# A change to a kernel

A Trainium2 kernel in raw Bass. Each change is traced through the code before it is run; then its result is given, and at the end why.

## The inputs

From the reference program:

~~~python
D_MODEL = 1024
BATCH = 1
SEQ = 512
DEPTH = 1
HEAD_DIM = 64
N_ATTN_HEADS = 8
ATTN_WIDTH = N_ATTN_HEADS * HEAD_DIM
N_CONV_GROUPS = 8
CONV_WIDTH = D_MODEL - ATTN_WIDTH
CONV_K = 3
IN_WIDTH = 3 * ATTN_WIDTH + 3 * CONV_WIDTH
DILATED_BRANCHES = ((128, 1), (512, 4), (2048, 16))
MAX_HALF = max(w // 2 for w, _ in DILATED_BRANCHES)
Q_BLOCK = 128
N_EXPERTS = 32
TOP_K = 4
D_FF = D_MODEL
SWIGLU_ALPHA = 1.702
SWIGLU_LIMIT = 7.0
EXPERT_BLOCK = 256
RMS_EPS = 1e-5
NEG_INF = -1e30
kernel_name = "hybrid_dilated_attn_shortconv_moe_encoder"
_drawn_inputs = setup_inputs
def setup_inputs(seed: int = 0) -> dict:
    key = jax.random.key(seed)
    ks = jax.random.split(key, 16)
    f32 = jnp.float32
    def gain(k, n):
        return jnp.ones((DEPTH, n), f32) + 0.02 * jax.random.normal(k, (DEPTH, n), f32)
    return {
        "x": jax.random.normal(ks[0], (BATCH, SEQ, D_MODEL), f32),
        "mix_norm_g": gain(ks[1], D_MODEL),
        "w_in": jax.random.normal(ks[2], (DEPTH, D_MODEL, IN_WIDTH), f32) * D_MODEL ** -0.5,
        "conv_w": jax.random.normal(ks[3], (DEPTH, CONV_K, CONV_WIDTH), f32) * CONV_K ** -0.5,
        "attn_out_norm_g": gain(ks[4], ATTN_WIDTH),
        "conv_out_norm_g": gain(ks[5], CONV_WIDTH),
        "w_out": jax.random.normal(ks[6], (DEPTH, D_MODEL, D_MODEL), f32) * D_MODEL ** -0.5,
        "ffn_norm_g": gain(ks[7], D_MODEL),
        "w_router": jax.random.normal(ks[8], (DEPTH, D_MODEL, N_EXPERTS), f32) * D_MODEL ** -0.5,
        "b_router": 0.01 * jax.random.normal(ks[9], (DEPTH, N_EXPERTS), f32),
        "w_gate_up": jax.random.normal(ks[10], (DEPTH, N_EXPERTS, D_MODEL, 2 * D_FF), f32) * D_MODEL ** -0.5,
        "b_gate_up": 0.01 * jax.random.normal(ks[11], (DEPTH, N_EXPERTS, 2 * D_FF), f32),
        "w_down": jax.random.normal(ks[12], (DEPTH, N_EXPERTS, D_FF, D_MODEL), f32) * D_FF ** -0.5,
        "b_down": 0.01 * jax.random.normal(ks[13], (DEPTH, N_EXPERTS, D_MODEL), f32),
        "final_norm_g": jnp.ones((D_MODEL,), f32) + 0.02 * jax.random.normal(ks[14], (D_MODEL,), f32),
    }
def setup_inputs(seed=0):
    import zlib
    import numpy as np
    out = dict(_drawn_inputs(seed))
    spreads = {}
    factors = {'b_gate_up': 8.0, 'b_down': 8.0, 'final_norm_g': 2.873}
    for name, (base, spread) in spreads.items():
        noise = np.random.default_rng([zlib.crc32(name.encode()), seed]).standard_normal(out[name].shape)
        drawn = base * np.exp(spread * noise) if base else spread * noise
        out[name] = __import__('jax').numpy.asarray(drawn.astype(out[name].dtype))
    for name, factor in factors.items():
        out[name] = (out[name] * factor).astype(out[name].dtype)
    return out
~~~

## The kernel

This version passes the check below. Parts that the changes do not touch are left out, as marked.

~~~python
from contextlib import ExitStack
import math
import concourse.bass as bass
from concourse import mybir
P = 128
F32 = mybir.dt.float32
F32R = mybir.dt.float32r
I32 = mybir.dt.int32
U32 = mybir.dt.uint32
ALU = mybir.AluOpType
ACT = mybir.ActivationFunctionType
AX = mybir.AxisListType
SEQ, D_MODEL = 512, 1024
TT = SEQ // P
KD = D_MODEL // P
HEADS, HEAD_DIM = 8, 64
AW = HEADS * HEAD_DIM
CW = D_MODEL - AW
NA, NC_ = AW // P, CW // P
BRANCHES = ((128, 1), (512, 4), (2048, 16))
E, TOPK = 32, 4
D_FF = D_MODEL
EPS = 1e-5
# ... lines 24 to 30 stand in the diff
ROWS = E * SEQ
NONE = 65535
MASKED = -1e30
def front_chunks():
# ... lines 35 to 43 left out
def build(nc, x, mix_norm_g, w_in, conv_w, attn_out_norm_g, conv_out_norm_g, w_out, ffn_norm_g,
          w_router, b_router, w_gate_up, b_gate_up, w_down, b_down, final_norm_g, out):
    chunks = front_chunks()
    N_IN = len(chunks)
    N_FRONT = N_IN + D_MODEL // (2 * P)
    tiles_of = [TT if c[0] == "v" else 2 for c in chunks]
# ... lines 50 to 56 stand in the diff
    def sem(name):
        return ctx.enter_context(nc.semaphore(name))
    def overlay(offset, *tensors):
        with ExitStack() as c:
            if offset:
                c.enter_context(nc.sbuf_tensor(f"before_{tensors[0][0]}", [P, offset // 4], F32))
            got = [c.enter_context(nc.sbuf_tensor(n, s, d)) for n, s, d in tensors]
        return got if len(got) > 1 else got[0]
    with ctx:
        raw01 = sb("raw01", [P, RAW_FRONT, CHUNK])
        hi01 = sb("hi01", [P, SPLIT_FRONT, CHUNK], F32R)
        lo01 = sb("lo01", [P, SPLIT_FRONT, CHUNK], F32R)
# ... lines 69 to 77 left out
        ss_f, std_f, rstd_f = (stats[:, 52 + TT * i:56 + TT * i] for i in range(3))
# ... lines 79 to 88 left out
        scatter_list = sb("scatter_list", [P, 4], U32)
        extra_sb = sb("extra_sb", [P, 1], I32)
        g_ffn_row = sb("g_ffn_row", [P, D_MODEL])
        w_r = sb("w_r", [P, KD, E])
        b_r = sb("b_r", [P, E])
        K, W = 1024, 896
        merged = overlay(0, ("merged", [P, KD, SEQ], F32))
        x_scaled = overlay(0, ("x_scaled", [P, TT, D_MODEL], F32))
        xnT_hi, xnT_lo = overlay(16 * K, ("xnT_hi", [P, KD, SEQ], F32R), ("xnT_lo", [P, KD, SEQ], F32R))
        qk_hi, qk_lo = overlay(48 * K, ("qk_hi", [P, 2, 2, SEQ], F32R), ("qk_lo", [P, 2, 2, SEQ], F32R))
        v_hi, v_lo = overlay(64 * K, ("v_hi", [P, TT, AW], F32R), ("v_lo", [P, TT, AW], F32R))
        x_sb = overlay(64 * K, ("x_sb", [P, TT, D_MODEL], F32))
        probs, pT_hi, pT_lo = overlay(80 * K, ("probs", [P, TT, SEQ], F32), ("pT_hi", [P, TT, SEQ], F32R),
                                      ("pT_lo", [P, TT, SEQ], F32R))
        diff, step4, step16, seen, seen_b, seen_c = overlay(
            80 * K, ("diff", [P, W], I32), ("step4", [P, W], I32), ("step16", [P, W], I32),
            ("seen", [P, W], F32), ("seen_b", [P, W], F32), ("seen_c", [P, W], F32))
        absd, log_m, bias_h, gb_sb, gc_sb, u_sb, z_sb, sq_sb, tap = overlay(
            104 * K, ("absd", [P, W], F32), ("log_m", [P, W], F32), ("bias_h", [P, W], F32),
            ("gb_sb", [P, SEQ], F32), ("gc_sb", [P, SEQ], F32), ("u_sb", [P, 2, SEQ], F32),
            ("z_sb", [P, SEQ + 2], F32), ("sq_sb", [P, 2, SEQ], F32), ("tap", [P, SEQ], F32))
        mT_hi, mT_lo = overlay(16 * K, ("mT_hi", [P, KD, SEQ], F32R), ("mT_lo", [P, KD, SEQ], F32R))
        x1 = overlay(48 * K, ("x1", [P, TT, D_MODEL], F32))
        x1T = overlay(64 * K, ("x1T", [P, KD, SEQ], F32))
        xn = overlay(32 * K, ("xn", [P, TT, D_MODEL], F32))
        b_raw_gu = overlay(80 * K, ("b_raw_gu", [2 * E, 2 * D_FF], F32))
        sq_x1, b_raw_dn = overlay(126 * K, ("sq_x1", [P, D_MODEL], F32), ("b_raw_dn", [2 * E, D_FF], F32))
        pick, iota_n = overlay(28 * K, ("pick", [P, TT, P], F32), ("iota_n", [P, P], F32))
        (logits, top_v, top_i, top_f, gexp, gsum, ex_e, chosen, chosen_p, mask, rank, dest_f, dest, entry,
         iota_e, base_e, tok_i, before, cnt_f, empty) = overlay(
            88 * K, ("logits", [P, TT, E], F32), ("top_v", [P, TT, 8], F32), ("top_i", [P, TT, 8], U32),
            ("top_f", [P, TT, TOPK], F32), ("gexp", [P, TT, TOPK], F32), ("gsum", [P, 2, TT], F32),
            ("ex_e", [P, TT, TOPK], F32), ("chosen", [P, TT, TOPK, E], F32),
            ("chosen_p", [P, TT, TOPK, E], F32), ("mask", [P, TT, E], F32), ("rank", [P, TT, E], F32),
            ("dest_f", [P, TT * TOPK], F32), ("dest", [P, TT * TOPK], U32),
# ... lines 124 to 129 stand in the diff
            ("aT_hi", [P, KD, P], F32R), ("aT_lo", [P, KD, P], F32R))
        x_got, gate_in, lin_in, sig_in = overlay(
            32 * K, ("x_got", [P, D_MODEL], F32), ("gate_in", [P, D_FF], F32),
            ("lin_in", [P, D_FF], F32), ("sig_in", [P, D_FF], F32))
        y_out = overlay(64 * K, ("y_out", [P, D_MODEL], F32))
        b_hl, raw2 = overlay(98 * K, ("b_hl", [2 * E, 3 * D_FF], F32R), ("raw2", [P, 2, CHUNK], F32))
        g_fin_row = overlay(80 * K, ("g_fin_row", [P, D_MODEL], F32))
# ... lines 137 to 160 left out
        mix_ready, mix_taken = sem("mix_ready"), sem("mix_taken")
        x1_turned, x1T_act_ready, x1T_dve_ready = sem("x1_turned"), sem("x1T_act_ready"), sem("x1T_dve_ready")
        router_ready = sem("router_ready")
        ss_1_ready, var_1_ready, std_1_ready, rstd_1_ready = (
# ... lines 165 to 171 stand in the diff
        entry_made, entry_ready = sem("entry_made"), sem("entry_ready")
        extra_ready = sem("extra_ready")
        lists_emptied, lists_ready = sem("lists_emptied"), sem("lists_ready")
        b_loaded, b_hi_ready, b_ready = sem("b_loaded"), sem("b_hi_ready"), sem("b_ready")
        w_loaded = [sem(f"w_loaded{i}") for i in range(RAW)]
# ... lines 177 to 181 left out
        sel_dn_ready, sel_dn_used = sem("sel_dn_ready"), sem("sel_dn_used")
        gu_clamped, sig_ready = sem("gu_clamped"), sem("sig_ready")
        lin_gated, act_ready = sem("lin_gated"), sem("act_ready")
        act_turned, aT_hi_ready, aT_lo_ready = sem("act_turned"), sem("aT_hi_ready"), sem("aT_lo_ready")
# ... lines 186 to 202 stand in the diff
            return j * JOB + (2 * GU_CHUNKS + i)
        def last_dn_chunk(j, i):
            return (j * JOB) + (GU_CHUNKS + i)
        GU0 = [i for i in range(GU_CHUNKS)]
# ... lines 207 to 209 left out
        assert JOB % RAW == 0 and JOB % SPLIT == 0
# ... lines 211 to 214 left out
        def fixed(eng, value):
            return value if isinstance(value, int) else eng.snap(eng.to_reg(value))
# ... lines 217 to 222 left out
        def jobs_end(eng):
            eng.wait_ge(extra_ready, 1)
            extra = eng.value_load(extra_sb[0:1, 0:1], min_val=0, max_val=TT - 1)
            return eng.snap(extra * E + E)
        def wait_used(eng, s):
            if s < N_IN:
                eng.wait_ge(proj_ready, first_tile[s + 1])
            elif (s - N_IN) % 2 == 0:
                eng.wait_ge(mix_half_used, (s - N_IN) // 2 + 1)
            else:
                eng.wait_ge(mix_ready, 2 * TT * ((s - N_IN) // 2 + 1))
        def wait_split_slot(eng, m):
            if m == 0:
# ... lines 236 to 243 stand in the diff
            for t in range(TT):
                sp.dma_start(x_sb[:, t, :], x[0, t * P:(t + 1) * P, :]).then_inc(x_loaded[t], 16)
            w_in_v = w_in[0].rearrange("(k p) n -> p k n", p=P)
            for s in range(N_FRONT):
                if s >= RAW_FRONT:
                    sp.wait_ge(front_hi, s - RAW_FRONT + 1)
                    sp.wait_ge(front_lo, s - RAW_FRONT + 1)
                slot = raw01[:, s % RAW_FRONT, :]
                for n in range(2):
# ... lines 253 to 256 left out
                    else:
                        c = 2 * (s - N_IN) + n
                        src, dst = w_out[0, c * P:(c + 1) * P, :], slot[:, n * D_MODEL:(n + 1) * D_MODEL]
                    sp.dma_start(dst, src).then_inc(front_loaded[s % RAW_FRONT], 16)
            def load_gu(e, i, m, slot_no):
                wait_slot(m, slot_no)
                sp.dma_start(raw_slot(slot_no % RAW), w_gate_up[0, e, i * P:(i + 1) * P, :])\
                  .then_inc(w_loaded[slot_no % RAW], 16)
            def load_dn(e, i, m, slot_no):
                wait_slot(m, slot_no)
                sp.dma_start(raw_slot(slot_no % RAW).rearrange("p (i n) -> p i n", i=2),
                             w_down[0, e, 2 * i * P:2 * (i + 1) * P, :].rearrange("(i p) n -> p i n", p=P))\
                  .then_inc(w_loaded[slot_no % RAW], 16)
            def wait_slot(m, slot_no):
                if not isinstance(m, int) or m >= RAW:
                    sp.wait_ge(w_hi_ready, m - (RAW - 1))
                    sp.wait_ge(w_lo_ready, m - (RAW - 1))
                elif m < RAW_FRONT:
                    s = N_IN + m
                    sp.wait_ge(front_hi, s + 1)
                    sp.wait_ge(front_lo, s + 1)
                elif m == RAW_FRONT:
                    sp.wait_ge(conv_ready, NC_)
                    sp.wait_ge(sq_attn_summed, NA)
                    sp.wait_ge(sq_conv_summed, NC_)
                    sp.wait_ge(scores_taken, HEADS * TT)
            def job(j):
                e, before_e = fixed(sp, expert(j)), fixed(sp, expert(j - 1))
# ... lines 285 to 291 left out
            end = jobs_end(sp)
            with sp.Fori(2, end) as j:
                job(j)
            for i in range(DN_CHUNKS):
                load_dn(E - 1, i, last_dn_chunk(end - 1, i), DN_LAST[i])
            sp.wait_ge(b_ready, 1)
            sp.dma_start(g_fin_row[:, :], final_norm_g.partition_broadcast(P)).then_inc(g_fin_loaded, 16)
            stored, used = fixed(sp, end * 16), fixed(sp, end * JOB)
            sp.wait_ge(y_stored, stored)
# ... lines 301 to 315 stand in the diff
            steps = 0
            def made(ins):
                nonlocal steps
                steps += 1
                ins.then_inc(pool_step, 1)
                pool.wait_ge(pool_step, steps)
            pool.iota(diff[:, :], pattern=[[-1, W]], base=(TT - 1) * P, channel_multiplier=1).then_inc(consts_made, 1)
# ... lines 323 to 325 left out
            pool.affine_select(out=ident[:, :], in_=ident[:, :], compare_op=ALU.not_equal, fill=1.0, base=0,
                               pattern=[[-1, P]], channel_multiplier=1).then_inc(consts_made, 1)
            pool.memset(ones[:, :], 1.0).then_inc(consts_made, 1)
            pool.memset(z_sb[:, :], 0.0).then_inc(consts_made, 1)
            made(pool.memset(sel_all[:, :], 0.0))
            for half in range(2):
                made(pool.affine_select(out=sel_all[:, :], in_=sel_all[:, :], compare_op=ALU.not_equal, fill=1.0,
                                        base=-half * E, pattern=[[-1, E]], channel_multiplier=1))
# ... lines 334 to 346 left out
            made(pool.tensor_scalar(seen[:, :], absd[:, :], float(half[0]), None, ALU.is_le))
            for step, reach in ((step4, half[1]), (step16, half[2])):
                made(pool.tensor_scalar(seen_b[:, :], step[:, :], 0, None, ALU.is_equal))
                made(pool.tensor_scalar(seen_c[:, :], absd[:, :], float(reach), None, ALU.is_le))
                made(pool.tensor_tensor(seen_b[:, :], seen_b[:, :], seen_c[:, :], ALU.mult))
                made(pool.tensor_tensor(seen[:, :], seen[:, :], seen_b[:, :], ALU.add))
            inv = HEAD_DIM ** 0.5
            made(pool.tensor_scalar(log_m[:, :], seen[:, :], 0.0, MASKED, ALU.is_equal, ALU.mult))
            for m in range(2, len(BRANCHES) + 1):
                made(pool.tensor_scalar(seen_b[:, :], seen[:, :], float(m), math.log(m) * inv,
                                        ALU.is_equal, ALU.mult))
                made(pool.tensor_tensor(log_m[:, :], log_m[:, :], seen_b[:, :], ALU.add))
            def bias(h):
# ... lines 360 to 362 left out
                made(pool.tensor_scalar(bias_h[:, :], absd[:, :], -slope * HEAD_DIM ** 0.5, None, ALU.mult))
                pool.tensor_tensor(bias_h[:, :], bias_h[:, :], log_m[:, :], ALU.add).then_inc(bias_ready, 1)
            def convolve(c):
                dst = merged[:, NA + c, :]
                pool.wait_ge(proj_taken, conv_tile(CONV_DONE[c]) + 1)
                made(pool.tensor_tensor(z_sb[:, 1:SEQ + 1], gc_sb[:, :], u_sb[:, c % 2, :], ALU.mult))
                made(pool.tensor_scalar(dst, z_sb[:, 0:SEQ], conv_c[:, 0, c:c + 1], None, ALU.mult))
                for i in (1, 2):
                    made(pool.tensor_scalar(tap[:, :], z_sb[:, i:SEQ + i], conv_c[:, i, c:c + 1], None, ALU.mult))
                    made(pool.tensor_tensor(dst, dst, tap[:, :], ALU.add))
                pool.tensor_tensor(dst, dst, gb_sb[:, :], ALU.mult).then_inc(conv_ready, 1)
# ... lines 374 to 382 left out
            for t in range(TT):
                pool.dma_start(x1[:, t, :], x[0, t * P:(t + 1) * P, :]).then_inc(x_again, 16)
            pool.wait_ge(heads_ready, HEADS)
            made(pool.memset(empty[:, :], NONE))
            pool.dma_start(lists.rearrange("(p r) c -> p (r c)", p=P), empty[:, :]).then_inc(lists_emptied, 16)
            pool.iota(iota_e[:, :], pattern=[[1, E]], base=0, channel_multiplier=0,
                      allow_small_or_imprecise_dtypes=True).then_inc(consts_made, 1)
            pool.iota(base_e[:, :], pattern=[[SEQ, E]], base=0, channel_multiplier=0,
                      allow_small_or_imprecise_dtypes=True).then_inc(consts_made, 1)
            made(pool.memset(before[:, :], 1.0))
# ... lines 393 to 408 stand in the diff
            for n in range(TT * TOPK):
                pool.indirect_dma_start(out=lists, out_offset=bass.IndirectOffsetOnAxis(ap=dest[:, n:n + 1], axis=0),
                                        in_=entry[:, n, :], in_offset=None, bounds_check=last_place,
                                        oob_is_err=False).then_inc(lists_ready, 16)
            pool.wait_ge(lists_ready, 16 * TT * TOPK)
# ... lines 414 to 416 left out
            def list_row(j):
                return fixed(pool, expert(j) * SEQ + round_(j) * P)
            def load_list(dst, row, done):
                pool.dma_start(dst[:, :], lists[bass.ds(row, P), :]).then_inc(done, 16)
            def gather(j):
                row, lists_, turns = list_row(j), fixed(pool, j * 16), fixed(pool, j * 2)
                if not (isinstance(j, int) and j == 1):
                    pool.wait_ge(x_gathered, j * 16 - 16)
                load_list(gather_list, row, gather_list_loaded)
                pool.wait_ge(x_got_cleared, 1)
                pool.wait_ge(gather_list_loaded, lists_)
                pool.wait_ge(got_turned, turns)
                pool.indirect_dma_start(out=x_got[:, :], out_offset=None, in_=xn_rows,
                                        in_offset=bass.IndirectOffsetOnAxis(ap=gather_list[:, 0:1], axis=0),
# ... lines 431 to 442 stand in the diff
                    pool.wait_ge(y_stored, j * 16)
                load_list(scatter_list, row, scatter_list_loaded)
            gather(1)
# ... lines 446 to 451 left out
            end = jobs_end(pool)
            with pool.Fori(2, end) as j:
                job(j)
            scatter(end - 2)
            load_scatter_list(end - 1)
            scatter(end - 1)
            pool.wait_ge(y_stored, end * 16)
            pool.wait_ge(x_gathered, end * 16)
        @block.scalar
        def _(act):
            act.dma_start(g_mix[:, :], mix_norm_g[0].rearrange("(k p) -> p k", p=P),
                          allow_slow_non_contiguous=True).then_inc(g_mix_loaded, 16)
            for t in range(TT):
                act.wait_ge(x_loaded[t], 16)
                act.activation(x_scaled[:, t, :], x_sb[:, t, :], ACT.Square, accum_out=ss_x[:, t:t + 1])\
# ... lines 467 to 470 left out
            for t in range(TT):
                act.activation(x_scaled[:, t, :], x_sb[:, t, :], ACT.Copy, scale=rstd_x[:, t:t + 1])\
                   .then_inc(x_scaled_ready, 1)
            def split_front(s):
                act.wait_ge(front_loaded[s % RAW_FRONT], 32 * (s // RAW_FRONT + 1))
                if s >= SPLIT_FRONT:
                    wait_used(act, s - SPLIT_FRONT)
                act.activation(hi01[:, s % SPLIT_FRONT, :], raw01[:, s % RAW_FRONT, :], ACT.Copy)\
# ... lines 479 to 481 left out
            for k in range(KD):
                act.wait_ge(xT_turned, k + 1)
                act.activation(xnT_hi[:, k, :], bank[k][:, :], ACT.Copy, scale=g_mix[:, k:k + 1])\
                   .then_inc(xnT_hi_ready, 1)
            split_front(1)
            def take(s, n):
                i, kind = first_tile[s] + n, chunks[s][0]
                if kind == "conv":
                    return
                act.wait_ge(proj_ready, i + 1)
                if kind == "v":
# ... lines 493 to 495 left out
                act.activation(dst, src, ACT.Copy).then_inc(proj_hi_ready, 1)
# ... lines 497 to 500 left out
            def take_head(h):
                half = slice(HEAD_DIM * (h % 2), HEAD_DIM * (h % 2) + HEAD_DIM)
                act.wait_ge(heads_ready, h + 1)
                act.activation(merged[half, h // 2, :], bank[6][half, :], ACT.Copy).then_inc(heads_taken, 1)
                if h % 2:
# ... lines 506 to 508 left out
                    act.activation(sq_sb[:, 0, :], merged[:, h // 2, :], ACT.Square).then_inc(sq_attn_ready, 1)
            def square_conv(c):
# ... lines 511 to 513 left out
                act.activation(sq_sb[:, 1, :], merged[:, NA + c, :], ACT.Square).then_inc(sq_conv_ready, 1)
            for h in range(HEADS):
# ... lines 516 to 520 left out
                for t in range(TT):
                    act.activation(probs[:, t, :], probs[:, t, :], ACT.Exp, bias=neg_max[:, h * TT + t:h * TT + t + 1],
                                   scale=HEAD_DIM ** -0.5, accum_out=den[:, h * TT + t:h * TT + t + 1])\
# ... lines 524 to 527 left out
                for c in range(TT):
                    act.wait_ge(probs_turned, h * TT + c + 1)
                    act.activation(pT_hi[:, c, :], bank[4 + c % 2][:, :], ACT.Copy).then_inc(pT_hi_ready, 1)
# ... lines 531 to 536 left out
            def split(m, slot_no, loads):
                act.wait_ge(w_loaded[slot_no % RAW], loads * 16)
                if isinstance(m, int) and m < SPLIT:
                    wait_split_slot(act, m)
                else:
                    act.wait_ge(w_used, m - (SPLIT - 1))
                act.activation(hi_slot(slot_no % SPLIT), raw_slot(slot_no % RAW), ACT.Copy).then_inc(w_hi_ready, 1)
            wait_used(act, N_IN - 1)
            act.wait_ge(params_loaded, 16 * 9)
            def split_merged(k):
                if k >= NA:
                    act.wait_ge(conv_ready, k - NA + 1)
                act.activation(mT_hi[:, k, :], merged[:, k, :], ACT.Copy, scale=g_merge[:, k:k + 1])\
# ... lines 550 to 566 left out
            act.activation(b_hl[:, 0:2 * D_FF], b_raw_gu[:, :], ACT.Copy).then_inc(b_hi_ready, 1)
            act.activation(b_hl[:, 2 * D_FF:3 * D_FF], b_raw_dn[:, :], ACT.Copy).then_inc(b_hi_ready, 1)
            split_front(N_IN + 3)
            split(0, 0, 1)
# ... lines 571 to 576 stand in the diff
                   .then_inc(ss_1_ready, 1)
            def take_x1T(t):
                act.wait_ge(x1_turned, 2 * t + 1)
                act.activation(x1T[:, 0:TT, t * P:(t + 1) * P],
                               bank[2 * t][:, :].rearrange("p (k n) -> p k n", k=TT), ACT.Copy)\
# ... lines 582 to 593 left out
            for t in range(TT):
                act.activation(xn[:, t, :], x1[:, t, :], ACT.Copy, scale=rstd_1[:, t:t + 1]).then_inc(xn_scaled, 1)
            split(2, 2, 1)
            act.wait_ge(gate_shift_ready, 1)
            act.activation(gexp[:, :, :], gexp[:, :, :], ACT.Exp).then_inc(gate_exp_ready, 1)
# ... lines 599 to 604 left out
            def gu(j, i):
                split(gu_chunk(j, i), GU[i], loads_of(j - 1, GU[i]))
            def dn(j, i):
                split(dn_chunk(j, i), DN[i], loads_of(j, DN[i]))
            def loads_of(jobs, slot_no):
                return jobs * (JOB // RAW) + (slot_no // RAW + 1)
            def turned(j, hi, bank_ready, hi_ready):
                for g in range(2):
                    act.wait_ge(bank_ready, j * 2 + (g + 1))
                    act.activation(hi[:, g * TT:(g + 1) * TT, :].rearrange("p k n -> p (k n)"), bank[6 + g][:, :],
                                   ACT.Copy).then_inc(hi_ready, 1)
            def sigmoid(j):
# ... lines 617 to 619 left out
                act.activation(sig_in[:, :], gate_in[:, :], ACT.Sigmoid, scale=ALPHA).then_inc(sig_ready, 1)
            def take_y(j):
                act.wait_ge(scatter_list_loaded, j * 16 + 16)
                for g in range(2):
# ... lines 624 to 630 stand in the diff
            for i in range(SPLIT, GU_CHUNKS):
                split(i, i, i // RAW + 1)
            def job(j, first=False):
                gu(j, 0)
                if first:
                    turned(1, xT_hi, got_turned, xT_hi_ready)
# ... lines 637 to 650 left out
            end = jobs_end(act)
            with act.Fori(2, end) as j:
                job(j)
            last = end - 1
            sigmoid(last)
            take_y(end - 2)
            split(last_dn_chunk(last, 0), DN_LAST[0], loads_of(last, DN_LAST[0]))
            turned(last, aT_hi, act_turned, aT_hi_ready)
            for i in range(1, DN_CHUNKS):
                split(last_dn_chunk(last, i), DN_LAST[i], loads_of(last, DN_LAST[i]))
            act.wait_ge(scatter_list_loaded, end * 16)
# ... lines 662 to 681 stand in the diff
            def did(ins):
                nonlocal steps
                steps += 1
                ins.then_inc(dve_step, 1)
                dve.wait_ge(dve_step, steps)
# ... lines 687 to 691 left out
            did(dve.tensor_copy(absd[:, :], diff[:, :]))
            dve.scalar_tensor_tensor(absd[:, :], absd[:, :], -1.0, absd[:, :], ALU.mult, ALU.max)\
               .then_inc(bits_ready, 1)
            dve.wait_ge(ss_x_ready, TT)
            dve.tensor_scalar(std_x, ss_x, 1.0 / D_MODEL, EPS, ALU.mult, ALU.add).then_inc(var_x_ready, 1)
            dve.wait_ge(std_x_ready, 1)
            dve.reciprocal(rstd_x, std_x).then_inc(rstd_x_ready, 1)
            def split_front(s):
                dve.wait_ge(front_hi, s + 1)
                dve.wait_ge(front_loaded[s % RAW_FRONT], 32 * (s // RAW_FRONT + 1))
                if s >= SPLIT_FRONT:
                    wait_used(dve, s - SPLIT_FRONT)
                dve.tensor_tensor(lo01[:, s % SPLIT_FRONT, :], raw01[:, s % RAW_FRONT, :],
                                  hi01[:, s % SPLIT_FRONT, :], ALU.subtract).then_inc(front_lo, 1)
            split_front(0)
            dve.wait_ge(g_mix_loaded, 16)
            for k in range(KD):
                dve.wait_ge(xnT_hi_ready, k + 1)
                dve.scalar_tensor_tensor(xnT_lo[:, k, :], bank[k][:, :], g_mix[:, k:k + 1], xnT_hi[:, k, :],
                                         ALU.mult, ALU.subtract).then_inc(xnT_lo_ready, 1)
            split_front(1)
            def take(s, n):
                i, kind = first_tile[s] + n, chunks[s][0]
                if kind == "conv":
# ... lines 716 to 724 left out
                if kind == "v":
# ... lines 726 to 735 left out
            for h in range(HEADS):
# ... lines 737 to 740 left out
                for t in range(TT):
                    dve.wait_ge(scores_ready, h * TT + t + 1)
                    shift = (TT - 1 - t) * P
                    dve.tensor_tensor_reduce(probs[:, t, :], bank[2 + t % 2][:, :], bias_h[:, shift:shift + SEQ],
                                             1.0, -3.0e38, ALU.add, ALU.max, max_s[:, h * TT + t:h * TT + t + 1])\
# ... lines 746 to 748 left out
                dve.tensor_scalar(neg_max[:, cols], max_s[:, cols], -HEAD_DIM ** -0.5, None, ALU.mult)\
# ... lines 750 to 754 left out
                did(dve.reciprocal(rden[:, cols], den[:, cols]))
                for t in range(TT):
                    dve.tensor_scalar(probs[:, t, :], probs[:, t, :], rden[:, h * TT + t:h * TT + t + 1], None,
                                      ALU.mult).then_inc(probs_ready, 1)
# ... lines 759 to 767 left out
            def split(m, slot_no):
                dve.wait_ge(w_hi_ready, m + 1)
                if isinstance(m, int) and m < SPLIT:
                    wait_split_slot(dve, m)
                else:
                    dve.wait_ge(w_used, m - (SPLIT - 1))
                dve.tensor_tensor(lo_slot(slot_no % SPLIT), raw_slot(slot_no % RAW), hi_slot(slot_no % SPLIT),
                                  ALU.subtract).then_inc(w_lo_ready, 1)
            def select(dst, j, ready, used):
                column = sel_all[:, bass.ds(fixed(dve, expert(j)), 1)].to_broadcast([2 * E, P])
                if not (isinstance(j, int) and j == 0):
                    dve.wait_ge(used, j)
                dve.tensor_scalar(dst[:, :], column, 1.0, None, ALU.mult).then_inc(ready, 1)
# ... lines 781 to 786 left out
            def split_merged(k):
                dve.wait_ge(mT_hi_ready, k + 1)
                dve.scalar_tensor_tensor(mT_lo[:, k, :], merged[:, k, :], g_merge[:, k:k + 1], mT_hi[:, k, :],
                                         ALU.mult, ALU.subtract).then_inc(mT_lo_ready, 1)
# ... lines 791 to 797 left out
            dve.tensor_reduce(ss_g, bank[7][:, 0:TT * KD].rearrange("p (t g k) -> p t g k", t=TT, g=2),
                                  AX.X, ALU.add).then_inc(sums_taken, 1)
            dve.wait_ge(sums_taken, 1)
            dve.tensor_scalar(std_g, ss_g, 1.0 / AW, EPS, ALU.mult, ALU.add).then_inc(var_g_ready, 1)
            dve.wait_ge(std_g_ready, 1)
            did(dve.reciprocal(rstd_g, std_g))
            split_front(N_IN + 2)
            dve.wait_ge(x_again, 16 * TT)
            for t in range(TT):
                for n in range(2):
                    dve.wait_ge(mix_ready, 2 * t + n + 1)
                    dst = x1[:, t, n * 512:(n + 1) * 512]
                    dve.scalar_tensor_tensor(dst, bank[2 * t + n][:, :], rstd_g[:, 2 * t:2 * t + 1], dst,
                                             ALU.mult, ALU.add).then_inc(mix_taken, 1)
            split_front(N_IN + 3)
            split(0, 0)
            for k in range(KD):
                ins = dve.tensor_scalar(w_r[:, k, :], w_r[:, k, :], g_ffn[:, k:k + 1], None, ALU.mult)
            ins.then_inc(w_r_ready, 1)
            dve.wait_ge(b_hi_ready, 2)
            for raw, cols in ((b_raw_gu, slice(0, 2 * D_FF)), (b_raw_dn, slice(2 * D_FF, 3 * D_FF))):
                ins = dve.tensor_tensor(b_hl[E:2 * E, cols], raw[E:2 * E, :], b_hl[E:2 * E, cols], ALU.subtract)
            ins.then_inc(b_ready, 1)
            def add_conv(t):
                for n in range(2):
                    dve.wait_ge(mix_ready, 2 * TT + 2 * t + n + 1)
                    dve.wait_ge(mix_taken, 2 * TT)
                    dst = x1[:, t, n * 512:(n + 1) * 512]
                    dve.scalar_tensor_tensor(dst, bank[2 * t + n][:, :], rstd_g[:, 2 * t + 1:2 * t + 2], dst,
                                             ALU.mult, ALU.add).then_inc(mix_taken, 1)
            def take_x1T(t):
                dve.wait_ge(x1_turned, 2 * t + 2)
# ... lines 830 to 835 stand in the diff
            take_x1T(1)
            add_conv(3)
            take_x1T(2)
            take_x1T(3)
            dve.wait_ge(ss_1_ready, TT)
            dve.tensor_scalar(std_1, ss_1, 1.0 / D_MODEL, EPS, ALU.mult, ALU.add).then_inc(var_1_ready, 1)
# ... lines 842 to 845 left out
            for t in range(TT):
                dve.wait_ge(router_ready, t + 1)
                did(dve.scalar_tensor_tensor(logits[:, t, :], bank[2 * t][:, 0:E], rstd_1[:, t:t + 1], b_r[:, :],
                                             ALU.mult, ALU.add))
                did(dve.max(top_v[:, t, :], logits[:, t, :]))
                did(dve.max_index(top_i[:, t, :], top_v[:, t, :], logits[:, t, :]))
                did(dve.tensor_copy(top_f[:, t, :], top_i[:, t, 0:TOPK]))
                did(dve.tensor_tensor(chosen[:, t, :, :], iota_e[:, :].unsqueeze(1).to_broadcast([P, TOPK, E]),
                                      top_f[:, t, :].unsqueeze(2).to_broadcast([P, TOPK, E]), ALU.is_equal))
                dve.tensor_reduce(mask[:, t, :], chosen[:, t, :, :].rearrange("p k e -> p e k"), AX.X, ALU.add)\
# ... lines 856 to 864 stand in the diff
                                  base_e[:, :].unsqueeze(1).to_broadcast([P, TT, E]), ALU.add))
            dve.wait_ge(iota_n_made, 1)
# ... lines 867 to 872 stand in the diff
            did(dve.tensor_reduce(dest_f[:, :], chosen_p[:, :, :, :].rearrange("p t k e -> p (t k) e"), AX.X, ALU.add))
            did(dve.tensor_copy(dest[:, :], dest_f[:, :]))
            dve.wait_ge(gate_exp_ready, 1)
            did(dve.tensor_reduce(gsum[:, 0, :], gexp[:, :, :], AX.X, ALU.add))
# ... lines 877 to 888 stand in the diff
            did(dve.tensor_reduce(cnt_f[:, 0:1], bank[5][:, 0:E], AX.X, ALU.max))
            did(dve.tensor_scalar(cnt_f[:, 1:2], cnt_f[:, 0:1], float(P), None, ALU.is_gt))
            for r in range(2, TT):
                did(dve.scalar_tensor_tensor(cnt_f[:, 1:2], cnt_f[:, 0:1], float(r * P), cnt_f[:, 1:2],
                                             ALU.is_gt, ALU.add))
            dve.tensor_copy(extra_sb[:, :], cnt_f[:, 1:2]).then_inc(extra_ready, 1)
            def gu(j, i):
                split(gu_chunk(j, i), GU[i])
            def dn(j, i):
                split(dn_chunk(j, i), DN[i])
# ... lines 899 to 909 left out
            def gate(j):
                dve.wait_ge(gu_clamped, j * 2 + 2)
                dve.scalar_tensor_tensor(lin_in[:, :], lin_in[:, :], 1.0, gate_in[:, :], ALU.add, ALU.mult)\
# ... lines 913 to 915 left out
                dve.tensor_tensor(lin_in[:, :], lin_in[:, :], sig_in[:, :], ALU.mult).then_inc(act_ready, 1)
            for i in range(SPLIT, GU_CHUNKS):
                split(i, i)
                if i == SPLIT:
# ... lines 920 to 942 left out
            end = jobs_end(dve)
            with dve.Fori(2, end) as j:
                job(j)
            last = end - 1
            select(sel_dn, last, sel_dn_ready, sel_dn_used)
            gate(last)
            split(last_dn_chunk(last, 0), DN_LAST[0])
# ... lines 950 to 977 stand in the diff
                pe.matmul(dst, a_hi, b_hi, start=start, stop=False)
                pe.matmul(dst, a_hi, b_lo, start=False, stop=False)
                return pe.matmul(dst, a_lo, b_hi, start=False, stop=stop)
# ... lines 981 to 987 left out
            def project(s, n, first=0, last=KD):
# ... lines 989 to 993 left out
                hi = hi01[:, s % 2, :].rearrange("p (k n) -> p k n", k=KD)
                lo = lo01[:, s % 2, :].rearrange("p (k n) -> p k n", k=KD)
# ... lines 996 to 1062 left out
            def turn_x1(t):
                pe.wait_ge(mix_taken, 2 * TT + 2 * t + 2)
                for g in range(2):
                    for k in range(TT):
                        ins = pe.transpose(bank[2 * t + g][:, k * P:(k + 1) * P],
                                           x1[:, t, (g * TT + k) * P:(g * TT + k + 1) * P], ident[:, :])
# ... lines 1069 to 1106 left out
            pe.wait_ge(w_r_ready, 1)
# ... lines 1108 to 1163 left out
            def bias_dn(j):
                pe.wait_ge(y_ready, j)
# ... lines 1166 to 1201 left out
            end = jobs_end(pe)
# ... lines 1203 to 1205 left out
            pe.wait_ge(xT_lo_ready, end * 2 + 2)
            turn_act(last)
            bias_dn(last)
            pe.wait_ge(aT_lo_ready, end * 2)
# ... lines 1210 to 1231 left out
~~~

## The check

Each version is built for the chip and then run in the instruction-level simulator with its race detector on. The run must end, and the outputs must be finite and agree with the reference within bounds. A version can fail by a data race, a semaphore race, a deadlock, NaN or inf, wrong values, a read of memory that it has not written, or a refusal by the build. The simulator fills memory that was never written with NaN and refuses most reads of bytes that still belong to an earlier tile.

## Change 1, to the kernel above

~~~diff
--- before.py
+++ after.py
@@ -24,7 +24,7 @@
 LIMIT, ALPHA = 7.0, 1.702
 CHUNK = 2048
 RAW_FRONT, SPLIT_FRONT = 4, 2
-RAW, SPLIT = 6, 3
+RAW, SPLIT = 6, 4
 GU_CHUNKS = D_MODEL // P
 DN_CHUNKS = D_FF // (2 * P)
 JOB = GU_CHUNKS + DN_CHUNKS
@@ -50,7 +50,7 @@
     first_tile = [sum(tiles_of[:i]) for i in range(N_IN + 1)]
     xn_rows = nc.dram_tensor("xn_rows", (SEQ, D_MODEL), F32, kind="Internal").ap()
     lists = nc.dram_tensor("lists", (ROWS, 4), U32, kind="Internal").ap()
-    y_rows = nc.dram_tensor("y_rows", (SEQ * TOPK, D_MODEL), F32, kind="Internal").ap()
+    sum_rows = nc.dram_tensor("sum_rows", (SEQ, D_MODEL), F32, kind="Internal").ap()
     ctx = ExitStack()
     def sb(name, shape, dt=F32):
         return ctx.enter_context(nc.sbuf_tensor(name, shape, dt))
@@ -124,6 +124,7 @@
             ("entry", [P, TT * TOPK, 4], U32), ("iota_e", [P, E], F32), ("base_e", [P, E], F32),
             ("tok_i", [P, 2, TT * TOPK], I32), ("before", [P, P], F32), ("cnt_f", [P, 4], F32),
             ("empty", [P, ROWS // P * 4], U32))
+        hi3, lo3 = overlay(48 * K, ("hi3", [P, CHUNK], F32R), ("lo3", [P, CHUNK], F32R))
         hi2, lo2 = overlay(0, ("hi2", [P, CHUNK], F32R), ("lo2", [P, CHUNK], F32R))
         xT_hi, xT_lo, aT_hi, aT_lo = overlay(
             16 * K, ("xT_hi", [P, KD, P], F32R), ("xT_lo", [P, KD, P], F32R),
@@ -165,7 +166,7 @@
             sem("ss_1_ready"), sem("var_1_ready"), sem("std_1_ready"), sem("rstd_1_ready"))
         xn_scaled, xn_dve_ready, xn_pool_ready, xn_stored = (
             sem("xn_scaled"), sem("xn_dve_ready"), sem("xn_pool_ready"), sem("xn_stored"))
-        w_r_ready = sem("w_r_ready")
+        w_r_ready, x1_stored = sem("w_r_ready"), sem("x1_stored")
         gate_shift_ready, gate_exp_ready = sem("gate_shift_ready"), sem("gate_exp_ready")
         mask_ready, rank_ready, counts_ready = sem("mask_ready"), sem("rank_ready"), sem("counts_ready")
         iota_n_made, pick_ready = sem("iota_n_made"), sem("pick_ready")
@@ -186,17 +187,15 @@
         y_half_ready, y_ready = sem("y_half_ready"), sem("y_ready")
         scatter_list_loaded, y_stored = sem("scatter_list_loaded"), sem("y_stored")
         g_fin_loaded = sem("g_fin_loaded")
-        y_loaded = [sem(f"y_loaded{i}") for i in range(2)]
-        y_added, ss_f_ready, var_f_ready, std_f_ready = (
-            sem("y_added"), sem("ss_f_ready"), sem("var_f_ready"), sem("std_f_ready"))
-        rstd_f_ready, out_scaled, out_ready, out_stored = (
-            sem("rstd_f_ready"), sem("out_scaled"), sem("out_ready"), sem("out_stored"))
+        sum_loaded = [sem(f"sum_loaded{t}") for t in range(TT)]
+        ss_f_ready, var_f_ready, std_f_ready = sem("ss_f_ready"), sem("var_f_ready"), sem("std_f_ready")
+        rstd_f_ready, out_ready, out_stored = sem("rstd_f_ready"), sem("out_ready"), sem("out_stored")
         def raw_slot(m):
             return raw01[:, m, :] if m < RAW_FRONT else raw2[:, m - RAW_FRONT, :]
         def hi_slot(m):
-            return hi01[:, m - 1, :] if m else hi2[:, :]
+            return [hi2[:, :], hi01[:, 0, :], hi01[:, 1, :], hi3[:, :]][m]
         def lo_slot(m):
-            return lo01[:, m - 1, :] if m else lo2[:, :]
+            return [lo2[:, :], lo01[:, 0, :], lo01[:, 1, :], lo3[:, :]][m]
         def gu_chunk(j, i):
             return i if isinstance(j, int) and j == 0 else (j - 1) * JOB + (GU_CHUNKS + i)
         def dn_chunk(j, i):
@@ -236,8 +235,11 @@
                 eng.wait_ge(mT_hi_ready, KD)
                 eng.wait_ge(mT_lo_ready, KD)
                 eng.wait_ge(sq_conv_ready, NC_)
+            elif m < SPLIT - 1:
+                wait_used(eng, N_FRONT - SPLIT_FRONT + m - 1)
             else:
-                wait_used(eng, N_FRONT - SPLIT + m)
+                eng.wait_ge(x1_stored, 16 * TT)
+                eng.wait_ge(xn_scaled, TT)
         block = ctx.enter_context(nc.Block())
         @block.sync
         def _(sp):
@@ -301,15 +303,10 @@
             sp.wait_ge(w_hi_ready, used)
             sp.wait_ge(w_lo_ready, used)
             for t in range(TT):
-                if t >= 2:
-                    sp.wait_ge(y_added, t - 1)
-                b = t % 2
-                sp.dma_start(raw01[:, 2 * b:2 * b + 2, :].rearrange("p a n -> p (a n)"),
-                             y_rows[t * P * TOPK:(t + 1) * P * TOPK, :].rearrange("(p k) n -> p (k n)", k=TOPK))\
-                  .then_inc(y_loaded[b], 16)
+                sp.dma_start(raw01[:, t, 0:D_MODEL], sum_rows[t * P:(t + 1) * P, :]).then_inc(sum_loaded[t], 16)
             for t in range(TT):
                 sp.wait_ge(out_ready, t + 1)
-                sp.dma_start(out[0, t * P:(t + 1) * P, :], x1[:, t, :]).then_inc(out_stored, 16)
+                sp.dma_start(out[0, t * P:(t + 1) * P, :], raw01[:, t, 0:D_MODEL]).then_inc(out_stored, 16)
             sp.wait_ge(out_stored, 16 * TT)
         @block.gpsimd
         def _(pool):
@@ -393,16 +390,15 @@
             pool.affine_select(out=before[:, :], in_=before[:, :], compare_op=ALU.is_gt, fill=0.0, base=0,
                                pattern=[[1, P]], channel_multiplier=-1).then_inc(consts_made, 1)
             made(pool.memset(entry[:, :, :], 0))
-            made(pool.iota(entry[:, :, 0].bitcast(I32), pattern=[[P, TT], [0, TOPK]], base=0, channel_multiplier=1))
-            pool.iota(entry[:, :, 1].bitcast(I32), pattern=[[P * TOPK, TT], [1, TOPK]], base=0,
-                      channel_multiplier=TOPK).then_inc(entry_made, 1)
+            pool.iota(entry[:, :, 0].bitcast(I32), pattern=[[P, TT], [0, TOPK]], base=0, channel_multiplier=1)\
+                .then_inc(entry_made, 1)
             wait_used(pool, N_FRONT - 1)
             pool.iota(iota_n[:, :], pattern=[[1, P]], base=0, channel_multiplier=0,
                       allow_small_or_imprecise_dtypes=True).then_inc(iota_n_made, 1)
             for t in range(2, TT):
                 pool.wait_ge(xn_scaled, t + 1)
                 pool.tensor_tensor(xn[:, t, :], xn[:, t, :], g_ffn_row[:, :], ALU.mult).then_inc(xn_pool_ready, 1)
-            last_place, last_row, last_token = pool.to_reg(ROWS - 1), pool.to_reg(SEQ * TOPK - 1), pool.to_reg(SEQ - 1)
+            last_place, last_token = pool.to_reg(ROWS - 1), pool.to_reg(SEQ - 1)
             pool.wait_ge(lists_emptied, 16)
             pool.wait_ge(entry_made, 1)
             pool.wait_ge(entry_ready, 1)
@@ -431,12 +427,14 @@
                                         bounds_check=last_token, oob_is_err=False).then_inc(x_gathered, 16)
             def scatter(j):
                 done = fixed(pool, j + 1)
+                pool.wait_ge(x1_stored, 16 * TT)
                 pool.wait_ge(lists_ready, 16 * TT * TOPK)
                 pool.wait_ge(y_half_ready, done)
                 pool.wait_ge(y_ready, done)
-                pool.indirect_dma_start(out=y_rows, in_=y_out[:, :], in_offset=None,
-                                        out_offset=bass.IndirectOffsetOnAxis(ap=scatter_list[:, 1:2], axis=0),
-                                        bounds_check=last_row, oob_is_err=False).then_inc(y_stored, 16)
+                pool.indirect_dma_start(out=sum_rows, in_=y_out[:, :], in_offset=None,
+                                        out_offset=bass.IndirectOffsetOnAxis(ap=scatter_list[:, 0:1], axis=0),
+                                        bounds_check=last_token, oob_is_err=False,
+                                        compute_op=ALU.add).then_inc(y_stored, 16)
             def load_scatter_list(j):
                 row = list_row(j)
                 if not (isinstance(j, int) and j == 0):
@@ -571,6 +569,7 @@
             split(1, 1, 1)
             def square_x1(t):
                 act.wait_ge(mix_taken, TT * 2 + 2 * t + 2)
+                act.dma_start(sum_rows[t * P:(t + 1) * P, :], x1[:, t, :]).then_inc(x1_stored, 16)
                 if t:
                     act.wait_ge(ss_1_ready, t)
                 act.activation(sq_x1[:, :], x1[:, t, :], ACT.Square, accum_out=ss_1[:, t:t + 1])\
@@ -624,7 +623,7 @@
                     if g == 0:
                         act.wait_ge(w_used, y_chunks(j))
                     act.activation(y_out[:, g * 512:(g + 1) * 512], bank[4 + g][:, :], ACT.Copy,
-                                   scale=scatter_list[:, 2:3].bitcast(F32)).then_inc(y_half_ready if g == 0 else y_ready, 1)
+                                   scale=scatter_list[:, 1:2].bitcast(F32)).then_inc(y_half_ready if g == 0 else y_ready, 1)
             def y_chunks(j):
                 return j * JOB + (2 * GU_CHUNKS + DN_CHUNKS)
             turned(0, xT_hi, got_turned, xT_hi_ready)
@@ -662,20 +661,17 @@
             act.wait_ge(y_stored, end * 16 - 16)
             act.wait_ge(w_used, end * JOB)
             act.activation(y_out[:, 0:512], bank[4][:, :], ACT.Copy,
-                           scale=scatter_list[:, 2:3].bitcast(F32)).then_inc(y_half_ready, 1)
+                           scale=scatter_list[:, 1:2].bitcast(F32)).then_inc(y_half_ready, 1)
             act.activation(y_out[:, 512:1024], bank[5][:, :], ACT.Copy,
-                           scale=scatter_list[:, 2:3].bitcast(F32)).then_inc(y_ready, 1)
-            for t in range(TT):
-                act.wait_ge(y_added, t + 1)
-                if t == 0:
-                    act.wait_ge(y_stored, end * 16)
-                else:
+                           scale=scatter_list[:, 1:2].bitcast(F32)).then_inc(y_ready, 1)
+            for t in range(TT):
+                act.wait_ge(sum_loaded[t], 16)
+                if t:
                     act.wait_ge(ss_f_ready, t)
-                act.activation(y_out[:, :], x1[:, t, :], ACT.Square, accum_out=ss_f[:, t:t + 1]).then_inc(ss_f_ready, 1)
+                act.activation(y_out[:, :], raw01[:, t, 0:D_MODEL], ACT.Square, accum_out=ss_f[:, t:t + 1])\
+                   .then_inc(ss_f_ready, 1)
                 act.wait_ge(var_f_ready, t + 1)
                 act.activation(std_f[:, t:t + 1], std_f[:, t:t + 1], ACT.Sqrt).then_inc(std_f_ready, 1)
-                act.wait_ge(rstd_f_ready, t + 1)
-                act.activation(x1[:, t, :], x1[:, t, :], ACT.Copy, scale=rstd_f[:, t:t + 1]).then_inc(out_scaled, 1)
         @block.vector
         def _(dve):
             steps = 0
@@ -830,6 +826,7 @@
                 dve.tensor_copy(x1T[:, TT:KD, t * P:(t + 1) * P],
                                 bank[2 * t + 1][:, :].rearrange("p (k n) -> p k n", k=TT)).then_inc(x1T_dve_ready, 1)
             add_conv(0)
+            split(1, 1)
             add_conv(1)
             take_x1T(0)
             add_conv(2)
@@ -856,9 +853,10 @@
                    .then_inc(mask_ready, 1)
             dve.tensor_tensor(gexp[:, :, :], top_v[:, :, 0:TOPK], top_v[:, :, 0:1].to_broadcast([P, TT, TOPK]),
                               ALU.subtract).then_inc(gate_shift_ready, 1)
-            for t in range(2):
+            def gain_xn(t):
                 dve.wait_ge(xn_scaled, t + 1)
                 dve.tensor_tensor(xn[:, t, :], xn[:, t, :], g_ffn_row[:, :], ALU.mult).then_inc(xn_dve_ready, 1)
+            gain_xn(0)
             dve.wait_ge(rank_ready, 1)
             dve.wait_ge(mask_ready, TT)
             did(dve.tensor_tensor(rank[:, :, :], bank[1][:, 0:TT * E].rearrange("p (t e) -> p t e", t=TT),
@@ -867,6 +865,7 @@
             for t in range(TT):
                 dve.tensor_scalar(pick[:, t, :], iota_n[:, :], rank[:, t, 0:1], mask[:, t, 0:1],
                                   ALU.is_equal, ALU.mult).then_inc(pick_ready, 1)
+            gain_xn(1)
             for t in range(TT):
                 did(dve.tensor_tensor(chosen_p[:, t, :, :], chosen[:, t, :, :],
                                       rank[:, t, :].unsqueeze(1).to_broadcast([P, TOPK, E]), ALU.mult))
@@ -877,12 +876,11 @@
             did(dve.reciprocal(gsum[:, 1, :], gsum[:, 0, :]))
             dve.wait_ge(entry_made, 1)
             for t in range(TT):
-                ins = dve.tensor_scalar(entry[:, t * TOPK:(t + 1) * TOPK, 2].bitcast(F32), gexp[:, t, :],
+                ins = dve.tensor_scalar(entry[:, t * TOPK:(t + 1) * TOPK, 1].bitcast(F32), gexp[:, t, :],
                                         gsum[:, 1, t:t + 1], None, ALU.mult)
             ins.then_inc(entry_ready, 1)
             dve.wait_ge(pool_step, 6)
             select(sel_gu, 0, sel_gu_ready, sel_gu_used)
-            split(1, 1)
             split(2, 2)
             turned(0, xT_hi, xT_lo, xT_hi_ready, xT_lo_ready)
             dve.wait_ge(counts_ready, 1)
@@ -950,28 +948,17 @@
             turned(last, aT_hi, aT_lo, aT_hi_ready, aT_lo_ready)
             for i in range(1, DN_CHUNKS):
                 split(last_dn_chunk(last, i), DN_LAST[i])
-            def scale(t):
+            dve.wait_ge(g_fin_loaded, 16)
+            for t in range(TT):
                 dve.wait_ge(ss_f_ready, t + 1)
                 dve.tensor_scalar(std_f[:, t:t + 1], ss_f[:, t:t + 1], 1.0 / D_MODEL, EPS, ALU.mult, ALU.add)\
                    .then_inc(var_f_ready, 1)
                 dve.wait_ge(std_f_ready, t + 1)
                 dve.reciprocal(rstd_f[:, t:t + 1], std_f[:, t:t + 1]).then_inc(rstd_f_ready, 1)
-            def gain(t):
-                dve.wait_ge(out_scaled, t + 1)
-                dve.tensor_tensor(x1[:, t, :], x1[:, t, :], g_fin_row[:, :], ALU.mult).then_inc(out_ready, 1)
-            dve.wait_ge(g_fin_loaded, 16)
-            for t in range(TT):
-                dve.wait_ge(y_loaded[t % 2], 16 * (t // 2 + 1))
-                for k in range(TOPK):
-                    row = raw01[:, 2 * (t % 2) + k // 2, (k % 2) * D_MODEL:(k % 2 + 1) * D_MODEL]
-                    ins = dve.tensor_tensor(x1[:, t, :], x1[:, t, :], row, ALU.add)
-                    if k < TOPK - 1:
-                        did(ins)
-                ins.then_inc(y_added, 1)
-                if t:
-                    gain(t - 1)
-                scale(t)
-            gain(TT - 1)
+                dve.wait_ge(rstd_f_ready, t + 1)
+                row = raw01[:, t, 0:D_MODEL]
+                dve.scalar_tensor_tensor(row, row, rstd_f[:, t:t + 1], g_fin_row[:, :], ALU.mult, ALU.mult)\
+                   .then_inc(out_ready, 1)
         @block.tensor
         def _(pe):
             def product(dst, a_hi, a_lo, b_hi, b_lo, start, stop):
~~~

### Trace

1. The hunks, in order.
- `SPLIT` 3 to 4: the ring of split slots.
- `y_rows` gives way to `sum_rows` (512 x 1024).
- `hi3, lo3` at 48K, 8 KiB each.
- New semaphore `x1_stored`.
- `y_loaded`, `y_added` and `out_scaled` go; `sum_loaded[t]` comes.
- `hi_slot`/`lo_slot` become lists of four.
- `wait_split_slot`: new branch for m=3.
- SP tail loads `sum_rows` into `raw01[:, t, 0:1024]` and stores from there.
- Pool: `entry` column 1 iota removed; the scatter adds into `sum_rows`.
- ACT: stores `x1` in `square_x1`; gate column 2 becomes 1; new tail.
- DVE: `split(1, 1)` moved earlier, `gain_xn` split up, new tail.

2. Space. `hi3`+`lo3` cover 48K to 64K. `x1` is 4 x 1024 x 4 B = 16 KiB at 48K, so exactly the same bytes. `xn` ends at 48K and `y_out` starts at 64K. Nothing else shown after the front part sits there, and no total grows.

3. May slot 3 be written over `x1`? Readers of `x1` are the DVE's own accumulations, the ACT store, the squares, the PE transposes and the `xn` copies. The m=3 branch waits `x1_stored` 64 and `xn_scaled` 4. The DVE issues `take_x1T(3)`, waiting `x1_turned` 8, before it computes `var_1`, and the scaling operand `rstd_1` descends from that. The exact ACT wait on it is left out. The guard itself looks sufficient.

4. Slots 1 and 2. Old: `N_FRONT - 3 + m` gives N_FRONT-2 and N_FRONT-1. New: `N_FRONT - 2 + m - 1` gives the same two. The assertion holds: JOB = 8+4 = 12, and 12 % 6 = 0, 12 % 4 = 0. This closes by arithmetic.

5. Who executes each split in job 0? On ACT the printed calls are `split(0, 0, 1)`, `split(1, 1, 1)`, `split(2, 2, 1)`, then `for i in range(SPLIT, GU_CHUNKS)`. Formerly the loop ran 3,4,5,6,7. Now it runs 4,5,6,7. On DVE the calls are `split(0, 0)`, the moved `split(1, 1)`, `split(2, 2)`, then the same loop, now 4 to 7. No hunk adds a call with m=3 on either engine.

6. Could an omitted, unchanged line do split 3? In the passing version the loop began at 3, so an unconditional extra call there would have split chunk 3 twice and pushed `w_hi_ready` one past the counts `m + 1`. An omitted call depending on SPLIT would be needed on both engines. The printed calls with literals 0, 1 and 2 make that improbable. Hence chunk 3 is split by neither engine, and the new branch in `wait_split_slot` has no caller.

7. Counts from there. After ACT splits 0,1,2, `w_hi_ready` = 3. ACT `split(4)` waits `w_used` >= 1 and gives 4. `split(5)` waits `w_used` >= 2 and gives 5. DVE `split(4)` waits `w_hi_ready` >= 5, satisfied only by ACT's chunk 5, then gives `w_lo_ready` = 4. ACT `split(6)` waits 3, and `split(7)` waits `w_used` >= 4, which needs PE to consume chunk 3. The PE waits are left out; if they follow the same count, chunk 3 is released at count 4 while slot 3 still holds `x1` bytes. Those bytes were written and are finite. They come from raw `sbuf_tensor` overlays, which this kernel reuses throughout.

8. Does the shortfall stop the machine? In general ACT and DVE counts lag one behind the chunk number. DVE's split of m needs ACT to have done m+1. Across a job boundary, PE's chunk 7 needs `w_lo_ready` 8, so DVE chunk 8, so `w_hi_ready` 9, so ACT chunk 9. ACT's `job(1, first=True)` does `gu(j, 0)` (chunk 8), then `turned(1, xT_hi, got_turned, ...)`, which needs PE's turns for job 1. Whether PE issues these before chunk 7 is left out, so a stop may occur here.

9. Failing that, the last trip. DVE's final `split(last_dn_chunk(last, 3), ...)` has m = last*12 + 8 + 3 = end*12 - 1. It waits `w_hi_ready` >= end*12. ACT has performed every chunk but 3, so the semaphore ends at end*12 - 1. DVE waits for ever. SP also has `used = fixed(sp, end * JOB)` and `sp.wait_ge(w_hi_ready, used)`, which is never met. The stop is certain on every schedule.

10. Does the missing count open a race? ACT `split(7)` into slot 3 waits `w_used` 4. SP's load of m waits `w_hi_ready` m-5, which now arrives one chunk later, so it is stricter. No new overlap is seen in the raw slots.

11. Scatter-add. The Trainium skill's DMA page says accumulating DMAs are SWDGE only, that duplicate indices within one lose additions, and that an earlier DMA on the same bytes must be awaited. It is issued from Pool. Tokens within one expert list are distinct, and 65535 exceeds `last_token`. `load_scatter_list(j)` waits `y_stored` j*16 before scatter j. The base rows are awaited by `x1_stored` 64. This part holds.

12. Columns. `entry` column 0 is the token and column 1 the gate; `scatter_list[:, 1:2]` and `[:, 0:1]` match. The removed iota's `made` is replaced by `entry_made` on the token iota. The first `made` steps, which `pool_step` 6 counts, lie earlier and are untouched.

13. Tail. `sum_loaded[t]` orders the ACT square. DVE waits `ss_f_ready` t+1 before overwriting the row in place, which covers ACT's read. The ACT write of `y_out` at t=0 follows `sum_loaded[0]`, which SP issues after `y_stored` reaches its end value. The gain row waits `g_fin_loaded`. Sound, but never reached.

14. Weighing. The one fault is chunk 3 left unsplit by both ACT and DVE. It first exposes a read of stale but written `x1` bytes, which might be refused as another tile's data. The certain stop is the count one short at the final waits, or earlier at a job boundary. The forecast is a deadlock, with the stale read as the main alternative.

Verdict before the run: it deadlocks (chance of passing: 4 in 100).

### Result

The version read memory that it had not written, or went out of bounds.

~~~text
RuntimeError: Attempt to read data for sbuf tensor hi3 (id: 103) accessed memory that's potentially conflicting with
  - x1 (line 63, 
~~~

## Trying a fix

Steps 5 to 7 found it. The message's `hi3` is split slot 3 and `x1` the tensor sharing its bytes at 48K; the reader and the rest are cut off. Both job 0 loops start at `SPLIT`, now 4, and must start at chunk 3 again.

~~~diff
--- before.py
+++ after.py
@@ -628,5 +628,5 @@
                 return j * JOB + (2 * GU_CHUNKS + DN_CHUNKS)
             turned(0, xT_hi, got_turned, xT_hi_ready)
-            for i in range(SPLIT, GU_CHUNKS):
+            for i in range(SPLIT - 1, GU_CHUNKS):
                 split(i, i, i // RAW + 1)
             def job(j, first=False):
@@ -913,5 +913,5 @@
                 dve.wait_ge(sig_ready, j + 1)
                 dve.tensor_tensor(lin_in[:, :], lin_in[:, :], sig_in[:, :], ALU.mult).then_inc(act_ready, 1)
-            for i in range(SPLIT, GU_CHUNKS):
+            for i in range(SPLIT - 1, GU_CHUNKS):
                 split(i, i)
                 if i == SPLIT:
~~~

Both engines now split chunks 3 to 7 in the loop, so `hi3` and `lo3` are written under the m=3 guard and the counts reach `end * JOB`. The left-out body under `if i == SPLIT` still follows chunk 4, whose split waits `w_used` 1, as chunk 3's did before the change. The risk is a second fault in the looser ring of four or in the new tail, which the first one hid. A pass is likelier. Chance of passing: 82 in 100.

The patched version passed the check.

The run confirms that filling chunk 3 on both engines is enough; the patched version was not run on a chip. It is a cure: `split` now runs on each engine with m=3, behind the existing guard, and nothing of the change is given up. The moved `split(1, 1)`, `gain_xn(1)` and the scatter-add passed along with it, but no run tested those hunks alone. The body under `if i == SPLIT` follows chunk 4's split, where in the kernel above the change it followed chunk 3's; its lines are left out, so only the pass speaks for that place.

## Why change 1 failed

The deciding rule is the one stated with the check: most reads of bytes that still belong to an earlier tile, made under another tensor's name, are refused. A cumulative semaphore does not enforce it, since a count of 4 says that four splits were made and not which four. The reader is likely a PE matmul of job 0, whose lines are left out.

Before the change `SPLIT` was 3, so the loop start happened to continue the literal calls for chunks 0, 1 and 2, and the ring had no slot over `x1`.

A chip would be harmed as well (not run): stale `x1` values would act as weights, and `w_hi_ready` could get no further than one below `end * JOB`, which `sp.wait_ge(w_hi_ready, used)` needs.

The trace in hindsight. Steps 5 and 6 found the cause, and step 7 reached the symptom: chunk 3 released at count 4 "while slot 3 still holds `x1` bytes". Step 7 then softened it with "Those bytes were written and are finite", treating overlay reuse as a licence. The check refuses most reads of bytes that belong to an earlier tile, finite or not.

Step 14 ranked the stop first, after step 9 had called it "certain on every schedule". The stop of step 9 lies at the end of the run, whereas ACT `split(7)` waits `w_used` 4, so chunk 3 must be consumed inside job 0 before chunk 7 can be split. The earlier stop that step 8 raised stayed unproven.

Step 9's arithmetic holds: the last DVE wait is `end*12` against `end*12 - 1` increments. That shortage is a consequence of the same omission, and the patched version does not have it. Step 3 judged the m=3 guard sufficient, but in the failing version nothing calls it; the patched version does, and passed.

Step 12 mixes up the two iotas: the removed column 1 iota carried `entry_made`, and the token iota gave up its `made` for that increment. Its conclusion is unaffected.

To carry over. When a ring constant is raised and also serves as a loop's start, list every chunk index that the literal calls and the loop produce on each producer. If one is missing, a cumulative semaphore can be satisfied by the next chunk, so look for an early read of the unfilled slot before a shortfall at the final waits.
